# A change to a kernel

A Trainium2 kernel in Tile. Each change is traced through the code before it is run; then its result is given, and at the end why.

## The inputs

From the reference program:

~~~python
D_MODEL = 2048
BATCH = 1
SEQ = 512
DEPTH = 1
GRID_W = 64
CTX_LEN = 256
FOURIER_GROUPS = 4
FOURIER_GROUP_W = 128
FOURIER_W = FOURIER_GROUPS * FOURIER_GROUP_W
MLA_HEADS = 8
Q_RANK = 512
KV_RANK = 256
QK_NOPE = 128
QK_ROPE = 64
QK_HEAD = QK_NOPE + QK_ROPE
V_HEAD = 128
ROPE_THETA = 10000.0
AXIS_PAIRS = QK_ROPE // 4
Q_BLOCK = 128
CONV_W = 512
CONV_K = 3
N_BRANCH = 3
D_FF = ((8 * D_MODEL // 3 + 255) // 256) * 256
N_MOD = 6
RMS_EPS = 1e-6
OFF_F = 0
OFF_CQ = OFF_F + FOURIER_W
OFF_CKV = OFF_CQ + Q_RANK
OFF_KR = OFF_CKV + KV_RANK
OFF_CX = OFF_KR + QK_ROPE
OFF_CB = OFF_CX + CONV_W
OFF_CC = OFF_CB + CONV_W
OFF_G = OFF_CC + CONV_W
N_IN = OFF_G + N_BRANCH * D_MODEL
kernel_name = "hybrid_fourier_mla_shortconv_dit"
_first_inputs = setup_inputs
_narrow_inputs = setup_inputs
~~~

The reference program's inputs, by name, type and shape:

~~~text
x: float32 [1, 512, 2048]
c: float32 [1, 2048]
ctx: float32 [1, 256, 2048]
c_ctx: float32 [2048]
w_ada: float32 [1, 2048, 12288]
b_ada: float32 [1, 12288]
norm_mix: float32 [1, 2048]
norm_ffn: float32 [1, 2048]
w_in: float32 [1, 2048, 9024]
b_gate: float32 [1, 6144]
q_a_norm: float32 [1, 512]
kv_a_norm: float32 [1, 256]
w_uq: float32 [1, 512, 1536]
w_ukv: float32 [1, 256, 2048]
q_norm: float32 [1, 192]
k_norm: float32 [1, 192]
w_f_out: float32 [1, 512, 2048]
w_mla_out: float32 [1, 1024, 2048]
conv_w: float32 [1, 3, 512]
w_conv_out: float32 [1, 512, 2048]
w_out: float32 [1, 2048, 2048]
w_ffn_gate: float32 [1, 2048, 5632]
w_ffn_up: float32 [1, 2048, 5632]
w_ffn_down: float32 [1, 5632, 2048]
~~~

## The kernel

This version passes the check below. Parts that the changes do not touch are left out, as marked.

~~~python
import math
from contextlib import ExitStack
import concourse.bass as bass
import concourse.tile as tile
from concourse import mybir
from concourse.masks import make_identity
from concourse._compat import with_exitstack
F32 = mybir.dt.float32
F32R = mybir.dt.float32r
BF16 = mybir.dt.bfloat16
AF = mybir.ActivationFunctionType
ALU = mybir.AluOpType
AX = mybir.AxisListType
PS = bass.MemoryType.PSUM
DR = bass.MemoryType.DRAM
P = 128
T = 512
D = 2048
KT = D // P
NCTX = 256
DFF = 5632
H = 8
NOPE = 128
ROPE = 64
KEYS = T + NCTX
OFF_CQ, OFF_CKV, OFF_CX, OFF_CB, OFF_CC, OFF_G = 512, 1024, 1344, 1856, 2368, 2880
EPS = 1e-6
@with_exitstack
def hybrid_block(ctx: ExitStack, tc: tile.TileContext, I, out):
# ... lines 30 to 32 left out
    w_uq, w_ukv = I["w_uq"][0], I["w_ukv"][0]
    const = ctx.enter_context(tc.tile_pool(name="const", bufs=1))
    tmp = ctx.enter_context(tc.tile_pool(name="tmp", bufs=3))
    small = ctx.enter_context(tc.tile_pool(name="small", bufs=2))
    ypool = ctx.enter_context(tc.tile_pool(name="ypool", bufs=8))
    dram = ctx.enter_context(tc.tile_pool(name="dram", bufs=1, space=DR))
    padr = ctx.enter_context(tc.tile_pool(name="padr", bufs=1, side="right"))
    for pool, n in ((const, 56), (padr, 56)):
        pad = pool.tile([P, n], F32, name="pad")
        nc.gpsimd.memset(pad, 0.0)
    def t2(name="t2"):
        return tmp.tile([P, 512], F32, tag="t2", name=name)
    def yt(name, dt):
        return ypool.tile([P, 2, 512], dt, tag="yt", name=name)
    def tk(t):
        return slice(t * P, (t + 1) * P)
    def split_load(src, a, n):
        raw = stage.tile([P, a, n], F32, tag="raw", name="raw")
        nc.sync.dma_start(raw, src)
        hi = stage.tile([P, a, n], F32R, tag="whi", name="whi")
        lo = stage.tile([P, a, n], F32R, tag="wlo", name="wlo")
        nc.scalar.copy(hi, raw)
        nc.vector.tensor_tensor(lo, raw, hi.bitcast(F32), op=sub)
        return hi, lo
    def wblk(w, k0, nk, c0, n):
        return split_load(w[k0 * P:(k0 + nk) * P, c0:c0 + n].rearrange("(k p) n -> p k n", p=P), nk, n)
    def mm3(ps, a, b, start, stop):
        nc.tensor.matmul(ps, a[0], b[0], start=start, stop=False)
        nc.tensor.matmul(ps, a[1], b[0], start=False, stop=False)
        nc.tensor.matmul(ps, a[0], b[1], start=False, stop=stop)
    def split_to(hi, lo, src):
        nc.scalar.copy(hi, src)
        nc.vector.tensor_tensor(lo, src, hi.bitcast(F32), op=sub)
    ident = const.tile([P, P], F32, name="ident")
    make_identity(nc, ident)
    ones = const.tile([P, P], F32, name="ones")
    nc.vector.memset(ones, 1.0)
    mhalf = const.tile([P, 8], F32, name="mhalf")
    nc.vector.memset(mhalf, -0.5)
    cols = const.tile([P, P], F32, name="cols")
    cols2 = const.tile([P, P], F32, name="cols2")
    C_C, C_CC, C_NM, C_NF, C_BG, C_QA, C_KVA, C_QN, C_KN = 0, 16, 32, 48, 64, 112, 116, 118, 119
    C2_BA, C2_CW = 0, 96
    def rsq(dst, v):
        nc.gpsimd.tensor_tensor(dst, v, mhalf[:, :v.shape[-1]], op=ALU.pow)
    silc = const.tile([P, 32], F32, name="silc")
    modc = const.tile([P, 4, 16], F32, name="modc")
    a2 = const.tile([P, 16], F32, name="a2")
    AL = const.tile([P, KT, 2], F32, name="AL")
    SH = const.tile([P, KT, 2], F32, name="SH")
    gqk = const.tile([P, 1], F32, name="gqk")
    st_q = const.tile([P, 4], F32, name="st_q")
    rcq = const.tile([P, 4], F32, name="rcq")
    rcq2 = const.tile([P, 4], F32, name="rcq2")
    st_kv = const.tile([P, 6], F32, name="st_kv")
    rkv = const.tile([P, 6], F32, name="rkv")
    rkv2 = const.tile([P, 6], F32, name="rkv2")
    krss = const.tile([P, 6], F32, name="krss")
    krot = const.tile([P, 6, ROPE], F32, name="krot")
    spx = [dram.tile([P, 2, 512], F32, name=f"spx{i}") for i in range(8)]
    spa = [dram.tile([P, 512], F32, name=f"spa{i}") for i in range(KT)]
    spg = [dram.tile([P, 512], F32, name=f"spg{i}") for i in range(KT)]
    spn = [[dram.tile([P, 2, 512], F32, name=f"spn{c}_{i}") for i in range(8)] for c in range(3)]
    spf = [dram.tile([P, 4, 256], F32, name=f"spf{i}") for i in range(DFF // 256)]
    actx = ExitStack()
    actp = actx.enter_context(tc.tile_pool(name="act1", bufs=16, reuse_waits="tile"))
    stage = actx.enter_context(tc.tile_pool(name="stage1", bufs=3, reuse_waits="tile"))
    sx = ExitStack()
    spool = sx.enter_context(tc.tile_pool(name="spool", bufs=6, reuse_waits="tile"))
    rx = ExitStack()
    rawpool = rx.enter_context(tc.tile_pool(name="rawpool", bufs=5, side="right", reuse_waits="tile"))
    psx = ExitStack()
    psp = psx.enter_context(tc.tile_pool(name="ps0", bufs=5, space=PS, reuse_waits="tile"))
    def bank(tag, name, bufs):
        return psp.tile([P, 512], F32, tag=tag, name=name, bufs=bufs)
    def act(name, dt):
        return actp.tile([P, 2, 512], dt, tag="act", name=name)
    order = ExitStack()
    order.enter_context(tc.manual_schedule(engines={mybir.EngineType.SP}))
    xs = small.tile([P, 4, 2], F32, name="xs", bufs=1)
    xT = [yt(f"xT{i}", F32) for i in range(8)]
    def load_tok(src, nt, half, ss, poolf):
        r = []
        for t in range(nt):
            x = poolf()
            nc.sync.dma_start(x, src[t * P:(t + 1) * P, half * 1024:(half + 1) * 1024])
            r.append(x)
        tok_stats(r, half, ss)
        return r
    def tok_stats(r, half, ss):
        for t, x in enumerate(r):
            junk = tmp.tile([P, 1024], BF16, tag="junk", name="junk", bufs=1)
            nc.scalar.activation(junk, x, AF.Square, accum_out=ss[:, t, half:half + 1])
    xr_ = [load_tok(I["x"][0], 4, 0, xs, lambda: spool.tile([P, 1024], F32, tag="s", name="xtok")),
           load_tok(I["x"][0], 4, 1, xs, lambda: actp.tile([P, 1024], F32, tag="act", name="xtok"))]
    rows = t2("rows")
    rows2 = t2("rows2")
    def load_rows(dst, r0, ap, n):
        (nc.scalar if dst is rows else nc.gpsimd).dma_start(dst[r0:r0 + n, :P], ap)
# ... lines 132 to 142 left out
    def x_tr(half):
        r = xr_[half]
        for k in range(8):
            kt = half * 8 + k
            pt = bank("tp", "ptx", 2)
            for t in range(4):
                nc.tensor.transpose(pt[:, t * P:(t + 1) * P], r[t][:, k * P:(k + 1) * P], ident)
            if half == 0 or k % 2 == 0:
                nc.vector.tensor_copy(xT[kt // 2][:, kt % 2], pt)
            else:
                nc.scalar.copy(xT[kt // 2][:, kt % 2], pt)
# ... lines 154 to 162 left out
    cst = [actp.tile([P, 8, P], F32R, tag="act", name=f"cst{i}") for i in range(2)]
# ... lines 164 to 170 left out
    def bcast_rows(dst, rs, n):
        pt = bank("tp", "ptb", 2)
        for t in range(n):
            dg = small.tile([P, P], F32, tag="dg", name="dg", bufs=2)
            nc.vector.tensor_scalar(dg, ident, rs[:, t:t + 1], None, op0=mul)
            nc.tensor.matmul(pt[:, t * P:(t + 1) * P], ones, dg, start=True, stop=True)
        nc.vector.tensor_copy(dst, pt[:, :n * P])
    def row_rstd(ss, n, width):
        ms = small.tile([P, 8], F32, tag="ms", name="ms")
        nc.vector.tensor_tensor(ms[:, :n], ss[:, :, 0], ss[:, :, 1], op=add)
        nc.vector.tensor_scalar(ms[:, :n], ms[:, :n], 1.0 / width, EPS, op0=mul, op1=add)
        rs = small.tile([P, 8], F32, tag="rs", name="rs")
        rsq(rs[:, :n], ms[:, :n])
        return rs
    rbc = spool.tile([P, 512], F32, tag="rbc", name="rbc", bufs=1)
# ... lines 186 to 190 left out
    rbc_c = spool.tile([P, NCTX], F32, tag="rbcc", name="rbc_c", bufs=1)
    POOL_UNITS = (0, 2, 4)
    fps = [bank("ps", f"fps{t}", 5) for t in range(4)]
    fq = []
    def f_step(n=1):
        for _ in range(n):
            if fq:
                c, j, t, fw = fq.pop(0)
                mm3(fps[t], (hh[c][:, j, tk(t)], hl[c][:, j, tk(t)]), fw,
                    c == 0 and j == 0, c == 7 and j == 1)
    for c in range(8):
        gv = bank("gv", "gv", 1) if c % 2 else bank("ps", "gv", 5)
        late = []
        for k2 in range(8):
            if k2 % 2:
                raw = stage.tile([P, 2, 2, 256], F32, tag="raw", name="raws")
            else:
                raw = rawpool.tile([P, 2, 2, 256], F32, tag="raws", name="raws", bufs=4)
# ... lines 209 to 212 left out
            hi = stage.tile([P, 2, 512], F32R, tag="whi", name="whi")
            lo = stage.tile([P, 2, 512], F32R, tag="wlo", name="wlo")
# ... lines 215 to 233 left out
        gs = small.tile([P, 4, 2, 2], F32, tag="gs", name="gs")
        nc.vector.tensor_copy(gs.rearrange("p a b c -> p (a b c)"), pt[:, :16])
        g2 = small.tile([P, 4, 2], F32, tag="g2", name="g2")
# ... lines 237 to 252 left out
        rawf = stage.tile([P, 2, 512], F32, tag="raw", name="rawf")
        nc.sync.dma_start(rawf, w_in[2 * c * P:2 * (c + 1) * P, 0:512].rearrange("(k p) n -> p k n", p=P))
        for j in range(2):
            fhi = rawpool.tile([P, 512], F32R, tag="fhi", name="fhi", bufs=3)
            flo = rawpool.tile([P, 512], F32R, tag="flo", name="flo", bufs=3)
# ... lines 258 to 260 left out
    Fh = [spool.tile([P, 2, 512], F32R, tag="s", name=f"Fh{i}") for i in range(2)]
    Fl = [spool.tile([P, 2, 512], F32R, tag="s", name=f"Fl{i}") for i in range(2)]
    for t in range(4):
        split_to(Fh[t // 2][:, t % 2], Fl[t // 2][:, t % 2], fps[t])
    def hk(kt, sl=slice(None)):
        return hh[kt // 2][:, kt % 2, sl], hl[kt // 2][:, kt % 2, sl]
    mod_steps = []
    mod_acc = [None]
    def mod_step(b, kt):
        raw = rpool_m.tile([P, 1024], F32, tag="mraw", name="mraw")
        nc.sync.dma_start(raw, w_ada[kt * P:(kt + 1) * P, 2 * D + b * 1024:2 * D + (b + 1) * 1024])
        if kt == 0:
            mod_acc[0] = apool.tile([P, 1024], F32, tag="macc", name="macc", bufs=1)
# ... lines 274 to 276 left out
        if kt == KT - 1:
            acc = mod_acc[0]
            pt = bank("tp", "ptm", 2)
            hi = stage.tile([P, 2, 512], F32R, tag="whi", name="mhi")
            lo = stage.tile([P, 2, 512], F32R, tag="wlo", name="mlo")
# ... lines 282 to 290 left out
            m, k0 = b // 2, (b % 2) * 8
            nc.vector.tensor_tensor(modc[:, m, k0:k0 + 8].rearrange("p (i j) -> p j i", i=2),
                                    pc[:, :8].rearrange("p (j i) -> p j i", i=2),
                                    cols2[:, C2_BA + 32 + b * 8:C2_BA + 40 + b * 8].rearrange("p (i j) -> p j i", i=2), op=add)
    for b in range(8):
        for kt in range(KT):
            mod_steps.append((b, kt))
    def mods(n=1):
        for _ in range(n):
            if mod_steps:
                mod_step(*mod_steps.pop(0))
    rx.close()
    cqx = ExitStack()
    cqp = cqx.enter_context(tc.tile_pool(name="cqp", bufs=4, side="right", reuse_waits="tile"))
    cqr = [spool.tile([P, 2, 512], F32, tag="s", name=f"cqr{i}") for i in range(2)]
    ctok = [[None, None], [None, None]]
    cqps = [bank("ps", f"cqp{t}", 5) for t in range(4)]
    for k2 in range(8):
        w = wblk(w_in, 2 * k2, 2, OFF_CQ, 512)
        nc.sync.dma_start(spx[k2], xT[k2])
        if 2 <= k2 < 6:
            i, t = (k2 - 2) // 2, k2 % 2
            ctok[i][t] = ypool.tile([P, 1024], F32, tag="yt", name="ctok")
            nc.sync.dma_start(ctok[i][t], I["ctx"][0][tk(t), i * 1024:(i + 1) * 1024])
        for j in range(2):
            kt = 2 * k2 + j
            for t in range(4):
                mm3(cqps[t], hk(kt, tk(t)), (w[0][:, j], w[1][:, j]), kt == 0, kt == KT - 1)
    for t in range(4):
        junk = tmp.tile([P, 1024], BF16, tag="junk", name="junk", bufs=1)
# ... lines 321 to 325 left out
    cqT = [[cqp.tile([P, 512], F32R, tag="cq3", name=f"cqT{j}{s}", bufs=8) for s in range(2)] for j in range(4)]
    for j in range(4):
# ... lines 328 to 332 left out
        nc.vector.scalar_tensor_tensor(cqT[j][1], pt, g, cqT[j][0].bitcast(F32), op0=mul, op1=sub)
    order.close()
    cs = small.tile([P, 2, 2], F32, name="cs", bufs=1)
    for half in range(2):
        tok_stats(ctok[half], half, cs)
    bcast_rows(rbc_c, row_rstd(cs, 2, D), 2)
    for q in range(4):
        hch[q] = ypool.tile([P, 4, NCTX], F32R, tag="yt", name=f"hch{q}")
        hcl[q] = ypool.tile([P, 4, NCTX], F32R, tag="yt", name=f"hcl{q}")
# ... lines 342 to 356 left out
    for k2 in range(8):
        w = wblk(w_in, 2 * k2, 2, OFF_CKV, 320)
        for j in range(2):
            kt = 2 * k2 + j
            ww = (w[0][:, j], w[1][:, j])
            for t in range(6):
                lhs = hk(kt, tk(t)) if t < 4 else (hch[kt // 4][:, kt % 4, tk(t - 4)], hcl[kt // 4][:, kt % 4, tk(t - 4)])
                mm3(kvp[t][:, :320], lhs, ww, kt == 0, kt == KT - 1)
    kvr = [spool.tile([P, 3, 320], F32, tag="s", name=f"kvr{i}") for i in range(2)]
    for t in range(6):
        junk = tmp.tile([P, 1024], BF16, tag="junk", name="junk", bufs=1)
        nc.scalar.activation(junk[:, :256], kvp[t][:, :256], AF.Square, accum_out=st_kv[:, t:t + 1])
        nc.scalar.activation(junk[:, :64], kvp[t][:, 256:320], AF.Square, accum_out=krss[:, t:t + 1])
        nc.vector.tensor_copy(kvr[t // 3][:, t % 3], kvp[t][:, :320])
    psx.close()
    psx = ExitStack()
    psp = psx.enter_context(tc.tile_pool(name="ps1", bufs=6, space=PS, reuse_waits="tile"))
    gx = ExitStack()
    gpool = gx.enter_context(tc.tile_pool(name="gpool", bufs=8, side="right", reuse_waits="tile"))
    nc.vector.tensor_scalar(st_kv, st_kv, 1.0 / 256, EPS, op0=mul, op1=add)
# ... lines 377 to 379 left out
    def rope_tables(pool, gain, name):
        cs = t2("rcs")[:, :256].rearrange("p (t s f) -> p t s f", t=4, s=2)
        nc.sync.dma_start(cs, I["rope"].rearrange("(t p) (s f) -> p t s f", p=P, s=2))
        gb = const.tile([P, ROPE], F32, name="gb" + name)
        nc.sync.dma_start(gb, gain[0, NOPE:].partition_broadcast(P))
        C = pool.tile([P, 4, ROPE], F32, tag="C" + name, name="C" + name, bufs=1)
        S = pool.tile([P, 4, ROPE], F32, tag="S" + name, name="S" + name, bufs=1)
        g1 = gb[:, 0:32].unsqueeze(1).broadcast_to([P, 4, 32])
        g2 = gb[:, 32:64].unsqueeze(1).broadcast_to([P, 4, 32])
        nc.vector.tensor_tensor(C[:, :, :32], cs[:, :, 0], g1, op=mul)
        nc.vector.tensor_tensor(C[:, :, 32:], cs[:, :, 0], g2, op=mul)
        nc.vector.scalar_tensor_tensor(S[:, :, :32], cs[:, :, 1], -1.0, g2, op0=mul, op1=mul)
        nc.vector.tensor_tensor(S[:, :, 32:], cs[:, :, 1], g1, op=mul)
        return C, S, gb
    Ck, Sk, gk = rope_tables(gpool, I["k_norm"], "k")
    for t in range(6):
        kr = kvr[t // 3][:, t % 3, 256:320]
        if t < 4:
            a = small.tile([P, 2, ROPE], F32, tag="ra", name="ra")
            b = small.tile([P, 2, ROPE], F32, tag="rb", name="rb")
# ... lines 400 to 402 left out
            nc.vector.tensor_tensor(krot[:, t], a[:, 0], b[:, 0], op=add)
        else:
            nc.vector.tensor_tensor(krot[:, t], kr, gk, op=mul)
    ckvT = [[cqp.tile([P, KEYS], F32R, tag="cq2", name=f"ckvT{j}{s}", bufs=4) for s in range(2)] for j in range(2)]
# ... lines 407 to 416 left out
    TH = T // 2 + 2
    G = [ypool.tile([P, 2, 2, 272], F32R, tag="yt", name=f"G{g}")[:, :, :, :TH] for g in range(4)]
    for tr in range(2):
# ... lines 420 to 427 left out
        for g in range(4):
            split_to(G[g][:, 0, tr], G[g][:, 1, tr], gp[g][:, :TH])
    dc = split_load(I["dft_c"].rearrange("s p n -> p s n"), 2, P)
    fTh = [yt(f"fTh{i}", F32R) for i in range(2)]
    fTl = [yt(f"fTl{i}", F32R) for i in range(2)]
    for g in range(4):
# ... lines 434 to 441 left out
        nc.vector.tensor_tensor(f[:, 257:512], sa[:, 255:0:-1], pb[:, 255:0:-1], op=add)
        split_to(fTh[g // 2][:, g % 2], fTl[g // 2][:, g % 2], f)
    gx.close()
    sx.close()
    rmx = ExitStack()
    rpool_m = rmx.enter_context(tc.tile_pool(name="mraw", bufs=3, reuse_waits="tile"))
    kv0p = cqx.enter_context(tc.tile_pool(name="kv0p", bufs=2, side="right", reuse_waits="tile"))
    ax = ExitStack()
    apool = ax.enter_context(tc.tile_pool(name="apool", bufs=2, side="right", reuse_waits="tile"))
    sel = apool.tile([P, 2, P], F32R, tag="sel", bufs=1, name="sel")
    nc.gpsimd.memset(sel.bitcast(F32), 0.0)
    for i in range(2):
        nc.scalar.copy(sel[:, i, i:i + 1], ones[:, :1])
    def proj_pair(w, c0, nkt, rhs, name, side=0):
        pp = [bank("ps", name, 6) for _ in range(2)]
        for k0 in range(0, nkt, 4):
            ww = wblk(w, k0, 4, c0, 256)
            mods(side)
            for k in range(4):
                kt = k0 + k
                for n in range(2):
                    mm3(pp[n], (ww[0][:, k, tk(n)], ww[1][:, k, tk(n)]), rhs(kt), kt == 0, kt == nkt - 1)
        return pp
    vTh = [yt(f"vTh{i}", F32R) for i in range(2)]
    vTl = [yt(f"vTl{i}", F32R) for i in range(2)]
    for i in range(2):
# ... lines 468 to 470 left out
        for n in range(2):
            ct = 2 * i + n
            wv = [cols2[:, C2_CW + 4 * k + ct:C2_CW + 4 * k + ct + 1] for k in range(3)]
            uu = apool.tile([P, 512], F32, tag="cu", name="cu", bufs=2)
            yy = apool.tile([P, 512], F32, tag="cy", name="cy", bufs=2)
# ... lines 476 to 479 left out
            nc.vector.scalar_tensor_tensor(yy[:, :511], uu[:, 1:], wv[2], yy[:, :511], op0=mul, op1=add)
            ys.append(yy)
        cb = proj_pair(w_in, OFF_CB + 256 * i, KT, hk, "pcb", 1)
        for n in range(2):
            nc.vector.tensor_tensor(ys[n], ys[n], cb[n], op=mul)
            split_to(vTh[i][:, n], vTl[i][:, n], ys[n])
    def fk(kt):
        return fTh[kt // 2][:, kt % 2], fTl[kt // 2][:, kt % 2]
    def vk(kt):
        return vTh[kt // 2][:, kt % 2], vTl[kt // 2][:, kt % 2]
    def gate(b, j, n, pp):
        s = apool.tile([P, 512], F32, tag="sg", name="sg", bufs=4)
        nc.scalar.activation(s, pp, AF.Sigmoid, bias=cols[:, C_BG + b * 16 + 2 * j + n:C_BG + b * 16 + 2 * j + n + 1])
        return s
    for j in range(8):
        c0 = 256 * j
        g0 = proj_pair(w_in, OFF_G + c0, KT, hk, "pg0", 1)
        s0 = [gate(0, j, n, g0[n]) for n in range(2)]
        yf = proj_pair(I["w_f_out"][0], c0, 4, fk, "pyf", 1)
        for n in range(2):
            nc.vector.tensor_tensor(s0[n], s0[n], yf[n], op=mul)
        g2_ = proj_pair(w_in, OFF_G + 2 * D + c0, KT, hk, "pg2", 1)
        s2 = [gate(2, j, n, g2_[n]) for n in range(2)]
        yc = proj_pair(I["w_conv_out"][0], c0, 4, vk, "pyc")
        for n in range(2):
            nc.vector.tensor_tensor(s2[n], s2[n], yc[n], op=mul)
            nc.gpsimd.tensor_tensor(s0[n], s0[n], s2[n], op=add)
            nc.sync.dma_start(spa[2 * j + n], s0[n])
        g1 = proj_pair(w_in, OFF_G + D + c0, KT, hk, "pg1", 1)
        for n in range(2):
            s1 = gate(1, j, n, g1[n])
            nc.sync.dma_start(spg[2 * j + n], s1)
    mods(200)
    raw = stage.tile([P, 2, 512], F32, tag="raw", name="raw")
    nc.sync.dma_start(raw, w_ukv[:, :512].rearrange("(k p) n -> p k n", p=P))
    kv0 = [kv0p.tile([P, 2, 512], F32R, tag="kv0", name=f"kv0{s}", bufs=2) for s in range(2)]
    split_to(kv0[0], kv0[1], raw)
    ax.close()
    rmx.close()
    actx.close()
    psx.close()
    bx = ExitStack()
    bpool = bx.enter_context(tc.tile_pool(name="bpool", bufs=4, reuse_waits="tile"))
    stage = bx.enter_context(tc.tile_pool(name="stageb", bufs=2, reuse_waits="tile"))
    rpool = bx.enter_context(tc.tile_pool(name="rpool", bufs=2, side="right", reuse_waits="tile"))
    psx = ExitStack()
    psp = psx.enter_context(tc.tile_pool(name="ps2", bufs=2, space=PS, reuse_waits="tile"))
    Cq, Sq, _ = rope_tables(rpool, I["q_norm"], "q")
    heads, attn = {}, []
    def prep(hp):
        kT = [bpool.tile([P, 4, KEYS], F32R, tag="kT", name=f"kT{s}") for s in range(2)]
        vv = [[bpool.tile([P, 3, 2, P], F32R, tag="vh", name=f"vh{u}"),
               kv0p.tile([P, 3, 2, P], F32R, tag="kv0", name=f"vl{u}", bufs=2) if hp == H // 2 - 1
               else ypool.tile([P, 3, 2, P], F32R, tag="yt", name=f"vl{u}")] for u in range(2)]
        qT = [bpool.tile([P, 4 - 2 * s, 512], F32R, tag=f"qT{s}", name=f"qT{s}", bufs=2) for s in range(2)]
        sq = small.tile([P, 4, 2], F32, tag="sq", name="sq")
        qsc = small.tile([P, 4, 2], F32, tag="qsc", name="qsc")
        heads[hp] = (qT, kT, vv, qsc)
        W = {}
        def kv_mm(t):
            if t == 0:
                W["kv"] = kv0 if hp == 0 else wblk(w_ukv, 0, 2, hp * 512, 512)
            kvw = W["kv"]
            if hp == 0 and t % 2:
                ps = psp.tile([P, 2, 512], F32, tag="sc", name="kvps", bufs=2)[:, 0]
            else:
                ps = bank("mm", "kvps", 2)
            for kt in range(2):
                mm3(ps, (ckvT[kt][0][:, tk(t)], ckvT[kt][1][:, tk(t)]), (kvw[0][:, kt], kvw[1][:, kt]), kt == 0, kt == 1)
            p3 = ps.rearrange("p (h s d) -> p h s d", h=2, s=2)
            ss = small.tile([P, 2], F32, tag="kss", name="kss")
            junk = tmp.tile([P, 1024], BF16, tag="junk", name="junk", bufs=1)
            for h in range(2):
                nc.scalar.activation(junk[:, :P], p3[:, h, 0], AF.Square, accum_out=ss[:, h:h + 1])
            nc.gpsimd.tensor_scalar(ss, ss, rkv2[:, t:t + 1], krss[:, t:t + 1], op0=mul, op1=add)
            rk = small.tile([P, 2], F32, tag="rk", name="rk")
            rsq(rk, ss)
            vh, vl = vv[t // 3][0][:, t % 3], vv[t // 3][1][:, t % 3]
            nc.scalar.activation(vh, p3[:, :, 1], AF.Copy, scale=rkv[:, t:t + 1])
            nc.vector.scalar_tensor_tensor(vl, p3[:, :, 1], rkv[:, t:t + 1], vh.bitcast(F32), op0=mul, op1=sub)
            kn = small.tile([P, 2], F32, tag="kn", name="kn")
            nc.gpsimd.tensor_scalar(kn, rk, rkv[:, t:t + 1], None, op0=mul)
            ks = t2("ks")
            for h in range(2):
                nc.scalar.activation(ks[:, tk(h)], p3[:, h, 0], AF.Copy, scale=kn[:, h:h + 1])
                nc.gpsimd.tensor_scalar(ks[:, 256 + P * h:256 + P * h + P].rearrange("p (u d) -> p u d", u=2),
                                        krot[:, t].unsqueeze(1).broadcast_to([P, 2, ROPE]), rk[:, h:h + 1], None, op0=mul)
            return ks
        def kv_tr(t, ks):
            pt = bank("tp", "ptk", 2)
            for i in range(4):
                nc.tensor.transpose(pt[:, tk(i)], ks[:, tk(i)], ident)
            pn = pt[:, :256].rearrange("p (a b) -> p a b", a=2)
            kh, kl = kT[0][:, :2, tk(t)], kT[1][:, :2, tk(t)]
            nc.scalar.activation(kh, pn, AF.Copy, scale=gqk)
            nc.vector.scalar_tensor_tensor(kl, pn, gqk, kh.bitcast(F32), op0=mul, op1=sub)
            split_to(kT[0][:, 2:, tk(t)], kT[1][:, 2:, tk(t)], pt[:, 256:].rearrange("p (a b) -> p a b", a=2))
        def q_mm(t):
            if t == 0:
                W["q"] = [wblk(w_uq, 2 * i, 2, hp * 384, 384) for i in range(2)]
            if hp == 0 and t % 2:
                ps = psp.tile([P, 2, 512], F32, tag="sc", name="qps", bufs=2)[:, 0]
            else:
                ps = bank("mm", "qps", 2)
            for kt in range(4):
                w = W["q"][kt // 2]
                mm3(ps[:, :384], (cqT[kt][0][:, tk(t)], cqT[kt][1][:, tk(t)]), (w[0][:, kt % 2], w[1][:, kt % 2]), kt == 0, kt == 3)
            p3 = ps[:, :384].rearrange("p (h d) -> p h d", h=2)
            junk = tmp.tile([P, 1024], BF16, tag="junk", name="junk", bufs=1)
            for h in range(2):
                nc.scalar.activation(junk[:, :192], p3[:, h], AF.Square, accum_out=sq[:, t, h:h + 1])
            qs = t2("qs")
            nc.scalar.copy(qs[:, :256].rearrange("p (h d) -> p h d", h=2), p3[:, :, :NOPE])
            ra = small.tile([P, 2, ROPE], F32, tag="ra", name="ra")
            rb = small.tile([P, 2, ROPE], F32, tag="rb", name="rb")
            x1, x2 = p3[:, :, 128:160], p3[:, :, 160:192]
            nc.vector.tensor_tensor(ra, p3[:, :, 128:192], Cq[:, t].unsqueeze(1).broadcast_to([P, 2, ROPE]), op=mul)
            nc.vector.tensor_tensor(rb[:, :, :32], x2, Sq[:, t, :32].unsqueeze(1).broadcast_to([P, 2, 32]), op=mul)
            nc.vector.tensor_tensor(rb[:, :, 32:], x1, Sq[:, t, 32:].unsqueeze(1).broadcast_to([P, 2, 32]), op=mul)
            nc.vector.tensor_tensor(qs[:, 256:].rearrange("p (h u d) -> p h u d", h=2, u=2),
                                    ra.unsqueeze(2).broadcast_to([P, 2, 2, ROPE]),
                                    rb.unsqueeze(2).broadcast_to([P, 2, 2, ROPE]), op=add)
            return qs
        def q_tr(t, qs):
            pt = bank("tp", "ptq", 2)
            for i in range(4):
                nc.tensor.transpose(pt[:, tk(i)], qs[:, tk(i)], ident)
            p4 = pt.rearrange("p (a b) -> p a b", a=4)
            nc.scalar.copy(qT[0][:, :, tk(t)], p4)
            nc.vector.tensor_tensor(qT[1][:, :, tk(t)], p4[:, :2], qT[0][:, :2, tk(t)].bitcast(F32), op=sub)
            nc.vector.tensor_tensor(qT[0][64:, 2:, tk(t)], p4[64:, 2:], qT[0][64:, 2:, tk(t)].bitcast(F32), op=sub)
            if t == 3:
                for u in range(4):
                    nc.vector.tensor_scalar(sq[:, u], sq[:, u], rcq2[:, u:u + 1], EPS, op0=mul, op1=add)
                rsq(qsc.rearrange("p a b -> p (a b)"), sq.rearrange("p a b -> p (a b)"))
                for u in range(4):
                    nc.vector.tensor_scalar(qsc[:, u], qsc[:, u], rcq[:, u:u + 1], 192.0 ** -0.5, op0=mul, op1=mul)
        prev = None
        for mmf, trf, n in ((kv_mm, kv_tr, 6), (q_mm, q_tr, 4)):
            for t in range(n):
                r = mmf(t)
                if prev is not None:
                    prev[0](*prev[1:])
                prev = (trf, t, r)
                yield
        prev[0](*prev[1:])
        yield
    def scores(i):
        hp, h, qt = i // 8, i // 4 % 2, i % 4
        qT, kT, vv, qsc = heads[hp]
        sc = psp.tile([P, 2, 512], F32, tag="sc", name="sc", bufs=2)
        for half in range(2):
            ksl = slice(384 * half, 384 * half + 384)
            o = sc[:, half, :384]
            mm3(o, (qT[0][:, h, tk(qt)], qT[1][:, h, tk(qt)]), (kT[0][:, h, ksl], kT[1][:, h, ksl]), True, False)
            for s in range(2):
                nc.tensor.matmul(o, qT[0][:, 2 + h, tk(qt)], kT[s][:, 2 + h, ksl], start=False, stop=s == 1)
        s3 = sc[:, :, :384]
        mx = small.tile([P, 1], F32, tag="mx", name="mx")
        nc.vector.reduce_max(mx, s3, axis=AX.XY)
        nb = small.tile([P, 1], F32, tag="nb", name="nb")
        nc.vector.tensor_scalar(nb, mx, qsc[:, qt, h:h + 1], -1.0, op0=mul, op1=mul)
        pr = rpool.tile([P, 2, 384], F32, tag="pr", name="pr")
        sm = small.tile([P, 1], F32, tag="sm", name="sm")
        nc.scalar.activation(pr, s3, AF.Exp, bias=nb, scale=qsc[:, qt, h:h + 1], accum_out=sm)
        ri = small.tile([P, 1], F32, tag="ri", name="ri")
        nc.vector.reciprocal(ri, sm)
        nc.vector.tensor_scalar(pr, pr, ri, None, op0=mul)
        return pr
    def transp(i, pr, PT):
        for half in range(2):
            pt = bank("tp", "ptp", 2)
            for b in range(3):
                nc.tensor.transpose(pt[:, tk(b)], pr[:, half, tk(b)], ident)
            p3t = pt[:, :384].rearrange("p (a b) -> p a b", a=3)
            split_to(PT[half][0][:, :, tk(i % 2)], PT[half][1][:, :, tk(i % 2)], p3t)
    def weigh(i, PT):
        hp, h, qp = i // 8, i // 4 % 2, i % 4 // 2
        vv = heads[hp][2]
        if hp == len(attn):
            attn.append((yt(f"ath{hp}", F32R), yt(f"atl{hp}", F32R)))
        av = bank("mm", "avps", 2)
        for kt in range(6):
            v = vv[kt // 3]
            mm3(av[:, :256], (v[0][:, kt % 3, h], v[1][:, kt % 3, h]), (PT[kt // 3][0][:, kt % 3], PT[kt // 3][1][:, kt % 3]),
                kt == 0, kt == 5)
        o = slice(256 * qp, 256 * qp + 256)
        split_to(attn[hp][0][:, h, o], attn[hp][1][:, h, o], av[:, :256])
    for _ in prep(0):
        pass
    NI = 4 * H
    nxt = iter(())
    PTs = {}
    prs = {0: scores(0)}
    for i in range(NI):
        if i % 8 == 0 and i // 8 + 1 < H // 2:
            nxt = prep(i // 8 + 1)
        if i % 2 == 0:
            PTs[i // 2] = [[rpool.tile([P, 3, 256], F32R, tag=f"PT{s}", name=f"PT{s}", bufs=3) for s in range(2)]
                           for _ in range(2)]
        if i + 1 < NI:
            prs[i + 1] = scores(i + 1)
        if i % 2 == 0 and i > 0:
            weigh(i - 1, PTs.pop(i // 2 - 1))
        transp(i, prs.pop(i), PTs[i // 2])
        next(nxt, None)
        if i % 8 in (1,3,5,6):
            next(nxt, None)
    weigh(NI - 1, PTs.pop(NI // 2 - 1))
    psx.close()
    bx.close()
    cqx.close()
    act2x = ExitStack()
    actp = act2x.enter_context(tc.tile_pool(name="act2", bufs=16, reuse_waits="tile"))
    stage = act2x.enter_context(tc.tile_pool(name="stage2", bufs=3, reuse_waits="tile"))
    ex = ExitStack()
    ep = ex.enter_context(tc.tile_pool(name="ep1", bufs=2, side="right", reuse_waits="tile"))
    psx = ExitStack()
    psp = psx.enter_context(tc.tile_pool(name="ps3", bufs=6, space=PS, reuse_waits="tile"))
    def ak(kt):
        return attn[kt // 2][0][:, kt % 2], attn[kt // 2][1][:, kt % 2]
    mh, ml = [], []
    for j in range(8):
        mh.append(act(f"mh{j}", F32R))
        ml.append(act(f"ml{j}", F32R))
        ld = []
        for n in range(2):
            g = ep.tile([P, 512], F32, tag="lg", name="lg", bufs=4)
            a = ep.tile([P, 512], F32, tag="la", name="la", bufs=4)
            nc.sync.dma_start(g, spg[2 * j + n])
            nc.sync.dma_start(a, spa[2 * j + n])
            ld.append((g, a))
        ym = proj_pair(I["w_mla_out"][0], 256 * j, 8, ak, "pym")
        for n in range(2):
            g, a = ld[n]
            nc.vector.tensor_tensor(g, g, ym[n], op=mul)
            nc.gpsimd.tensor_tensor(a, a, g, op=add)
            split_to(mh[j][:, n], ml[j][:, n], a)
    def mk(kt):
        return mh[kt // 2][:, kt % 2], ml[kt // 2][:, kt % 2]
    ex.close()
    MS = (0, 3, 2, 5, 4, 6, 1)
    FO = (0, 2, 6, 4, 3, 1, 5)
    wg, wu, wd = I["w_ffn_gate"][0], I["w_ffn_up"][0], I["w_ffn_down"][0]
    NP = DFF // 256
    CH = ((0, 8), (8, 8), (16, 6))
    wx = ExitStack()
    wpool = wx.enter_context(tc.tile_pool(name="wforms", bufs=3, side="right", reuse_waits="tile"))
    raws, forms = {}, {}
    seq = [[("u" if w else "g", j, "h", (wg, wu)[w], 0, 8) for w in (0, 1)] for j in range(NP)]
    seq = [seq[0]] + [[b] for p in seq[1:] for b in p]
    for q, (p0, n_p) in enumerate(CH):
        seq += [[(q, j, q, wd, 2 * p0, n_p)] for j in range(8)]
    G = []
    for bs in seq:
        G += [(b, c) for c in range(bs[0][5] // 2) for b in bs]
    PL = 12
    def is_plain(i):
        return i < PL or G[i][0][0] not in ("g", "u")
    def load_w(i):
        if i < len(G):
            (_, j, _, w, r0, _), c = G[i]
            r0 = (r0 + 4 * c) * P
            raws[i] = wpool.tile([P, 2, 4, P], F32, tag="raw", name="raw", bufs=2)
            nc.sync.dma_start(raws[i].rearrange("p u (b q) n -> p (u b) (q n)", b=2),
                              w[r0:r0 + 4 * P, 256 * j:256 * j + 256].rearrange("(k p) n -> p k n", p=P))
    def form_w(i):
        if i < len(G):
            r = raws.pop(i)
            hi = wpool.tile([P, 2, 7, P], F32R, tag="fhi", name="whi")
            lo = wpool.tile([P, 2, 7, P], F32R, tag="flo", name="wlo")
            forms[i] = (hi, lo)
            if is_plain(i):
                split_to(hi[:, :, 0:4], lo[:, :, 0:4], r)
                return
            f = wpool.tile([P, 2, 4, P], F32, tag="wsum", name="wsum", bufs=2)
            nc.gpsimd.tensor_tensor(f[:, :, 0:2], r[:, :, 1:3], r[:, :, 3:4].broadcast_to([P, 2, 2, P]), op=add)
            nc.gpsimd.tensor_tensor(f[:, :, 2], f[:, :, 0], r[:, :, 2], op=add)
            nc.gpsimd.tensor_tensor(f[:, :, 3], f[:, :, 2], r[:, :, 0], op=add)
            split_to(hi[:, :, 0:3], lo[:, :, 0:3], r[:, :, 0:3])
            split_to(hi[:, :, 3:7], lo[:, :, 3:7], f)
    ex = ExitStack()
    ep = ex.enter_context(tc.tile_pool(name="ep2", bufs=2, side="right", reuse_waits="tile"))
    xa = [None] * 8
    sqa = ep.tile([P, 512], F32, tag="sqa", name="sqa", bufs=1)
    nc.vector.scalar_tensor_tensor(a2, modc[:, 2], 1.0, cols[:, C_NF:C_NF + 16], op0=add, op1=mul)
    pms = bank("tp", "pms", 2)
    def mk(kt):
        return mh[kt // 2][:, kt % 2], ml[kt // 2][:, kt % 2]
    def sumsq(s, start, stop):
        for t in range(4):
            nc.tensor.matmul(pms[:, t:t + 1], s[:, tk(t)], ones[:, :1], start=start and t == 0, stop=stop and t == 3)
    order = ExitStack()
    for j in range(8):
        xr = ep.tile([P, 2, 512], F32, tag="xr", name="xr", bufs=1)
        nc.sync.dma_start(xr, spx[j])
        if j == 7:
            sumsq(sqa, True, False)
        po = proj_pair(I["w_out"][0], 256 * j, KT, mk, "pwo")
        xn = ep.tile([P, 2, 512], F32, tag="xn", name="xn", bufs=1)
        xa[j] = yt(f"xa{j}", F32)
        if j == 7:
            order.enter_context(tc.manual_schedule())
            load_w(3)
            load_w(4)
        for n in range(2):
            kt = 2 * j + n
            nc.vector.scalar_tensor_tensor(xn[:, n], po[n], modc[:, 0, kt:kt + 1], xr[:, n], op0=mul, op1=add)
            if kt == 0:
                nc.scalar.activation(sqa, xn[:, n], AF.Square)
            else:
                s = t2("sq2")
                nc.scalar.activation(s, xn[:, n], AF.Square)
                if j < 7:
                    nc.gpsimd.tensor_tensor(sqa, sqa, s, op=add)
                else:
                    sumsq(s, False, n == 1)
        for n in range(2):
            nc.scalar.activation(xa[j][:, n], xn[:, n], AF.Copy, scale=a2[:, 2 * j + n:2 * j + n + 1])
        nc.sync.dma_start(spn[0][j], xn)
        if j in (3, 4, 5):
            load_w(j - 3)
            form_w(j - 3)
    ms = small.tile([P, 8], F32, tag="ms", name="ms")
    nc.vector.tensor_scalar(ms[:, :4], pms[:, :4], 1.0 / D, EPS, op0=mul, op1=add)
    rs = small.tile([P, 8], F32, tag="rs", name="rs")
    rsq(rs[:, :4], ms[:, :4])
    rb2 = bank("tp", "ptb", 2)
    for t in range(4):
        dg = ep.tile([P, P], F32, tag="dg2", name="dg2", bufs=4)
        nc.vector.tensor_scalar(dg, ident, rs[:, t:t + 1], None, op0=mul)
        nc.tensor.matmul(rb2[:, tk(t)], ones, dg, start=True, stop=True)
    rbs = tmp.tile([P, 512], F32, tag="junk", name="rbs", bufs=1)
    def norm(c, rb):
        h = xa[c]
        if c == 0:
            for j in range(2):
                nc.vector.tensor_tensor(h[:, j], h[:, j], rb, op=mul)
        else:
            nc.vector.tensor_tensor(h, h, rb.unsqueeze(1).broadcast_to([P, 2, 512]), op=mul)
        for j in range(2):
            nc.scalar.activation(h[:, j], h[:, j], AF.Identity, bias=modc[:, 1, 2 * c + j:2 * c + j + 1])
    norm(0, rb2)
    nc.scalar.copy(rbs, rb2)
    ex.close()
    psx.close()
    act2x.close()
    mx_ = ExitStack()
    mpool = mx_.enter_context(tc.tile_pool(name="mpool", bufs=8, reuse_waits="tile"))
    psx = ExitStack()
    psp = psx.enter_context(tc.tile_pool(name="ps4", bufs=2, space=PS, reuse_waits="tile"))
    mv, arr = {}, {}
    def load_a(q, p):
        arr[q, p] = yt("araw", F32).rearrange("p a (b n) -> p (a b) n", b=2)
        nc.sync.dma_start(arr[q, p], spf[CH[q][0] + p])
    def form_a(q, p):
        m = mv[q, p] = mpool.tile([P, 2, 7, 256], F32R, tag="mv", name=f"mv{p}")
        split_to(m[:, 0, 0:4], m[:, 1, 0:4], arr.pop((q, p)))
    def form_h(p):
        b = xa[p].rearrange("p k (h t) -> p (k h) t", h=2)
        m = mv["h", p] = mpool.tile([P, 2, 7, 256], F32R, tag="mv", name=f"mv{p}")
        if p == 0:
            for j in range(2):
                split_to(m[:, 0, 2 * j:2 * j + 2], m[:, 1, 2 * j:2 * j + 2], b[:, 2 * j:2 * j + 2])
        else:
            split_to(m[:, 0, 0:4], m[:, 1, 0:4], b)
        if p < 6:
            norm(p + 2, rbs)
    def form_hs(p):
        b = xa[p].rearrange("p k (h t) -> p (k h) t", h=2)
        m = mv["h", p]
        ta = t2("ta").rearrange("p (a n) -> p a n", a=2)
        tb = t2("tb")[:, :256]
        nc.gpsimd.tensor_tensor(ta, b[:, 3:4].broadcast_to([P, 2, 256]), b[:, 1:3], op=sub)
        nc.vector.tensor_tensor(tb, b[:, 1], ta[:, 1], op=sub)
        nc.vector.tensor_tensor(b[:, 0], b[:, 0], tb, op=sub)
        split_to(m[:, 0, 4:6], m[:, 1, 4:6], ta)
        split_to(m[:, 0, 6], m[:, 1, 6], tb)
    def form_h0(p):
        b = xa[p].rearrange("p k (h t) -> p (k h) t", h=2)
        split_to(mv["h", p][:, 0, 3], mv["h", p][:, 1, 3], b[:, 0])
    def plain(sp, hi, lo, q, c, n_p):
        for u in range(2):
            m = mv[q, 2 * c + u]
            for k in range(2):
                for n in range(2):
                    w = 2 * k + n
                    mm3(sp[:, 2 * n:2 * n + 2].rearrange("p a n -> p (a n)"), (hi[:, u, w], lo[:, u, w]),
                        [m[:, x, 2 * k:2 * k + 2].rearrange("p a n -> p (a n)") for x in range(2)],
                        c + u + k == 0, 2 * c + u + 1 == n_p and k == 1)
    def products(sp, hi, lo, q, c, n_p):
        for u in range(2):
            m = mv[q, 2 * c + u]
            first, last = c + u == 0, 2 * c + u == n_p - 1
            for f in FO:
                o = sp[:, f]
                nc.tensor.matmul(o, hi[:, u, f], m[:, 0, MS[f]], start=first and f % 2 == 0, stop=False, skip_group_check=True)
                nc.tensor.matmul(o, lo[:, u, f], m[:, 0, MS[f]], start=False, stop=False, skip_group_check=True)
                nc.tensor.matmul(o, hi[:, u, f], m[:, 1, MS[f]], start=False, stop=last, skip_group_check=True)
    def recombine(sp, out):
        wk = yt("wk", F32).rearrange("p a (b n) -> p (a b) n", b=2)
        nc.scalar.copy(wk[:, 0], sp[:, 2])
        nc.vector.tensor_tensor(wk[:, 1], sp[:, 5], wk[:, 0], op=sub)
        nc.vector.tensor_tensor(wk[:, 2:4], sp[:, 3:5], wk[:, 1:2].broadcast_to([P, 2, 256]), op=add)
        nc.vector.tensor_tensor(out[:, 0], sp[:, 0], wk[:, 0], op=add)
        nc.vector.tensor_tensor(out[:, 1], sp[:, 6], wk[:, 2], op=sub)
        nc.vector.tensor_tensor(out[:, 2], sp[:, 1], wk[:, 3], op=add)
        nc.vector.tensor_tensor(out[:, 3], sp[:, 4], wk[:, 2], op=add)
    halves = {}
    def load_x(kind, j):
        xds[j] = yt("xd", F32)
        nc.sync.dma_start(xds[j], spn[kind][j])
    def close_block(kind, j, sp, last):
        pl = sp[:, 0:4]
        if kind in ("g", "u"):
            if kind == "u" and j == 0:
                o = pl
            elif kind == "g" and j == 0:
                o = wpool.tile([P, 2, 4, P], F32, tag="wsum", name="fo", bufs=2).rearrange("p u q n -> p (u q n)") \
                    .rearrange("p (a n) -> p a n", a=4)
                nc.scalar.activation(o, pl, AF.Silu)
            else:
                o = yt("fo", F32).rearrange("p a (b n) -> p (a b) n", b=2)
                if (kind, j) == ("g", 1):
                    nc.scalar.activation(o, pl, AF.Silu)
                else:
                    recombine(sp, o)
                    yield
                    if kind == "g":
                        nc.scalar.activation(o, o, AF.Silu)
            if kind == "g":
                halves[j] = o
            else:
                g = halves.pop(j)
                (nc.gpsimd if j else nc.vector).tensor_tensor(g, g, o, op=mul)
                nc.sync.dma_start(spf[j], g)
            return
        xd = xds.pop(j)
        po = pl.rearrange("p (a b) n -> p a (b n)", b=2)
# ... lines 919 to 938 left out
    def at(i, *w):
        beside.setdefault(i, []).append(w)
# ... lines 941 to 955 left out
    for i, (b, c) in enumerate(G):
# ... lines 957 to 964 left out
        if c == 0:
            sps[b[:2]] = psp.tile([P, 8, 256], F32, tag="sp", name="pf" + {"g": "g", "u": "u"}.get(b[0], "d"))
# ... lines 967 to 976 left out
        for _ in x:
# ... lines 978 to 982 left out
_INS = ["x", "c", "ctx", "c_ctx", "w_ada", "b_ada", "norm_mix", "norm_ffn", "w_in", "b_gate", "q_a_norm", "kv_a_norm",
        "w_uq", "w_ukv", "q_norm", "k_norm", "w_f_out", "w_mla_out", "conv_w", "w_conv_out", "w_out",
        "w_ffn_gate", "w_ffn_up", "w_ffn_down"]
def _tables():
    import numpy as np
    t = np.arange(T)
    inv = (np.float32(10000.0) ** (-np.arange(16, dtype=np.float32) / np.float32(16))).astype(np.float32)
    ang = np.concatenate([(t // 64)[:, None].astype(np.float32) * inv, (t % 64)[:, None].astype(np.float32) * inv], axis=1)
    rope = np.concatenate([np.cos(ang), np.sin(ang)], axis=1).astype(np.float32)
    a = 2 * np.pi * ((t[:, None] * np.arange(T // 2 + 2)[None]) % T) / T
    dft_t = np.stack([np.cos(a), np.sin(a)]).astype(np.float32)
    n = np.arange(P)
    b = 2 * np.pi * ((n[:, None] * n[None]) % P) / P
    dft_c = (np.stack([np.cos(b), np.sin(b)]) / math.sqrt(T * P)).astype(np.float32)
    return {"rope": rope, "dft_t": dft_t, "dft_c": dft_c}
def kernel(**inputs):
# ... lines 999 to 1007 left out
    for name, v in given.items():
        a = _np.ascontiguousarray(v)
        arrays[f"in_{name}_dram"] = a
        aps[name] = nc.dram_tensor(f"in_{name}_dram", a.shape, _mybir.dt.from_np(a.dtype), kind="ExternalInput").ap()
    o = nc.dram_tensor("out_0_dram", (T, D), _mybir.dt.from_np(_np.dtype("float32")), kind="ExternalOutput").ap()
# ... lines 1013 to 1017 left out
~~~

## The check

Each version is built for the chip and then run in the instruction-level simulator with its race detector on. The run must end, and the outputs must be finite and agree with the reference within bounds. A version can fail by a data race, a semaphore race, a deadlock, NaN or inf, wrong values, a read of memory that it has not written, or a refusal by the build. The simulator fills memory that was never written with NaN and refuses most reads of bytes that still belong to an earlier tile. Tile gives a tile its slot at its first write; tiles of one tag take their slots in the order in which the code first writes them, while other ready work may be reordered; a deadlock over slots is found when the kernel is built.

## Change 1, to the kernel above

~~~diff
--- before.py
+++ after.py
@@ -527,6 +527,19 @@
     Cq, Sq, _ = rope_tables(rpool, I["q_norm"], "q")
     heads, attn = {}, []
     def prep(hp):
+        W = {}
+        def raw_load(w, k0, c0, n):
+            raw = stage.tile([P, 2, n], F32, tag="raw", name="raw")
+            nc.sync.dma_start(raw, w[k0 * P:(k0 + 2) * P, c0:c0 + n].rearrange("(k p) n -> p k n", p=P))
+            return raw
+        def split_raw(raw, n):
+            hi = stage.tile([P, 2, n], F32R, tag="whi", name="whi")
+            lo = stage.tile([P, 2, n], F32R, tag="wlo", name="wlo")
+            split_to(hi, lo, raw)
+            return hi, lo
+        R = {} if hp == 0 else {"kv": raw_load(w_ukv, 0, hp * 512, 512)}
+        R[0] = raw_load(w_uq, 0, hp * 384, 384)
+        yield
         kT = [bpool.tile([P, 4, KEYS], F32R, tag="kT", name=f"kT{s}") for s in range(2)]
         vv = [[bpool.tile([P, 3, 2, P], F32R, tag="vh", name=f"vh{u}"),
                kv0p.tile([P, 3, 2, P], F32R, tag="kv0", name=f"vl{u}", bufs=2) if hp == H // 2 - 1
@@ -535,10 +548,7 @@
         sq = small.tile([P, 4, 2], F32, tag="sq", name="sq")
         qsc = small.tile([P, 4, 2], F32, tag="qsc", name="qsc")
         heads[hp] = (qT, kT, vv, qsc)
-        W = {}
         def kv_mm(t):
-            if t == 0:
-                W["kv"] = kv0 if hp == 0 else wblk(w_ukv, 0, 2, hp * 512, 512)
             kvw = W["kv"]
             if hp == 0 and t % 2:
                 ps = psp.tile([P, 2, 512], F32, tag="sc", name="kvps", bufs=2)[:, 0]
@@ -559,6 +569,8 @@
             nc.vector.scalar_tensor_tensor(vl, p3[:, :, 1], rkv[:, t:t + 1], vh.bitcast(F32), op0=mul, op1=sub)
             kn = small.tile([P, 2], F32, tag="kn", name="kn")
             nc.gpsimd.tensor_scalar(kn, rk, rkv[:, t:t + 1], None, op0=mul)
+            return t, p3, rk, kn
+        def kv_scale(t, p3, rk, kn):
             ks = t2("ks")
             for h in range(2):
                 nc.scalar.activation(ks[:, tk(h)], p3[:, h, 0], AF.Copy, scale=kn[:, h:h + 1])
@@ -575,8 +587,6 @@
             nc.vector.scalar_tensor_tensor(kl, pn, gqk, kh.bitcast(F32), op0=mul, op1=sub)
             split_to(kT[0][:, 2:, tk(t)], kT[1][:, 2:, tk(t)], pt[:, 256:].rearrange("p (a b) -> p a b", a=2))
         def q_mm(t):
-            if t == 0:
-                W["q"] = [wblk(w_uq, 2 * i, 2, hp * 384, 384) for i in range(2)]
             if hp == 0 and t % 2:
                 ps = psp.tile([P, 2, 512], F32, tag="sc", name="qps", bufs=2)[:, 0]
             else:
@@ -614,16 +624,35 @@
                 rsq(qsc.rearrange("p a b -> p (a b)"), sq.rearrange("p a b -> p (a b)"))
                 for u in range(4):
                     nc.vector.tensor_scalar(qsc[:, u], qsc[:, u], rcq[:, u:u + 1], 192.0 ** -0.5, op0=mul, op1=mul)
+        W["kv"] = kv0 if hp == 0 else split_raw(R["kv"], 512)
+        yield
         prev = None
-        for mmf, trf, n in ((kv_mm, kv_tr, 6), (q_mm, q_tr, 4)):
-            for t in range(n):
-                r = mmf(t)
-                if prev is not None:
-                    prev[0](*prev[1:])
-                prev = (trf, t, r)
-                yield
-        prev[0](*prev[1:])
-        yield
+        for t in range(6):
+            if prev is not None:
+                ks = kv_scale(*prev)
+            yield
+            new = kv_mm(t)
+            if prev is not None:
+                kv_tr(t - 1, ks)
+            prev = new
+            if t == 4:
+                W["q"] = [split_raw(R[0], 384)]
+            if t == 5:
+                R[1] = raw_load(w_uq, 2, hp * 384, 384)
+            yield
+        for t in range(4):
+            if t == 0:
+                ks = kv_scale(*prev)
+                W["q"].append(split_raw(R[1], 384))
+            yield
+            new = q_mm(t)
+            if t == 0:
+                kv_tr(5, ks)
+            else:
+                q_tr(t - 1, prev)
+            prev = new
+            yield
+        q_tr(3, prev)
     def scores(i):
         hp, h, qt = i // 8, i // 4 % 2, i % 4
         qT, kT, vv, qsc = heads[hp]
@@ -642,6 +671,8 @@
         pr = rpool.tile([P, 2, 384], F32, tag="pr", name="pr")
         sm = small.tile([P, 1], F32, tag="sm", name="sm")
         nc.scalar.activation(pr, s3, AF.Exp, bias=nb, scale=qsc[:, qt, h:h + 1], accum_out=sm)
+        return pr, sm
+    def divide(pr, sm):
         ri = small.tile([P, 1], F32, tag="ri", name="ri")
         nc.vector.reciprocal(ri, sm)
         nc.vector.tensor_scalar(pr, pr, ri, None, op0=mul)
@@ -668,24 +699,30 @@
     for _ in prep(0):
         pass
     NI = 4 * H
-    nxt = iter(())
+    nxt = prep(1)
+    next(nxt)
     PTs = {}
-    prs = {0: scores(0)}
+    order = ExitStack()
+    order.enter_context(tc.manual_schedule())
+    prs = {0: divide(*scores(0))}
     for i in range(NI):
-        if i % 8 == 0 and i // 8 + 1 < H // 2:
-            nxt = prep(i // 8 + 1)
         if i % 2 == 0:
             PTs[i // 2] = [[rpool.tile([P, 3, 256], F32R, tag=f"PT{s}", name=f"PT{s}", bufs=3) for s in range(2)]
                            for _ in range(2)]
-        if i + 1 < NI:
-            prs[i + 1] = scores(i + 1)
+        ahead = scores(i + 1) if i + 1 < NI else None
         if i % 2 == 0 and i > 0:
             weigh(i - 1, PTs.pop(i // 2 - 1))
+        next(nxt, None)
         transp(i, prs.pop(i), PTs[i // 2])
-        next(nxt, None)
-        if i % 8 in (1,3,5,6):
+        for _ in range(3 if i % 8 in (1, 3, 5, 6) else 1):
             next(nxt, None)
+        if i % 8 == 7 and i // 8 + 2 < H // 2:
+            nxt = prep(i // 8 + 2)
+            next(nxt)
+        if ahead:
+            prs[i + 1] = divide(*ahead)
     weigh(NI - 1, PTs.pop(NI // 2 - 1))
+    order.close()
     psx.close()
     bx.close()
     cqx.close()
~~~

### Trace

1. The hunks in order.
- prep head: adds `raw_load`, `split_raw`, dict `R`, early `nc.sync` loads into tag `raw` and a yield. The stage pool has bufs=2 and tags raw, whi and wlo.
- `W = {}` moves up, and the kv weight split leaves `kv_mm`.
- `kv_mm` is cut in two: `return t, p3, rk, kn`, then a new `kv_scale` that writes `ks`. This touches PSUM tag mm (or sc for hp 0) and small tags rk and kn.
- `q_mm` loses its weight load.
- The driver of prep is rewritten with more yields, with splits at t==4 and q t==0.
- `scores` returns `pr, sm`; a new `divide` holds the reciprocal and multiply.
- Main loop: `prep(1)` starts early, `manual_schedule()` covers all engines, the count and place of `next` change, and `divide` moves to the end of the trip.

2. Does each prep finish before its heads are read? The yields are 1 (after the loads), 1 (after the kv split), 6×2 and 4×2, so 22; call 23 runs `q_tr(3, prev)`. Call 1 is made at creation. Local trips give 2,4,2,4,2,4,4,2 calls, since each trip has one call and then 3 or 1. After local trips 0 to 6 that is 22, so 23 with the creation call. `q_tr(3)` and the `qsc` work are therefore traced in trip 6, and `scores(8)` opens trip 7. The fit is exact. `prep(2)` is created at the end of trip 7 and `prep(3)` at the end of trip 15; at i=23 the test `i // 8 + 2 < H // 2` is 4 < 4, false. `scores(16)` and `scores(24)` meet the same count.

3. Are the values handed on under the right names? In t=0 of the kv loop `prev` is None and only `kv_mm(0)` runs. At t=1, `ks = kv_scale(*prev)` unpacks (0, p3, rk, kn), and `kv_tr(t - 1, ks)` writes column block 0. After t=5, `prev` is the tuple of 5; q t=0 scales it and calls `kv_tr(5, ks)`. From q t=1, `q_tr(t - 1, prev)` receives qs, and the last call takes t=3. All six kT blocks and four qT blocks are written. `heads[hp]` is set on call 2, before any reader.

4. Is there a slot cycle on the weights? For hp≥1, raw holds kv (slot a) and R[0] (slot b). Call 2 splits kv, which frees a. At t==4, `split_raw(R[0], 384)` frees b and takes the second whi/wlo slot. At t==5, `R[1]` loads with both raw slots free. At q t==0, `split_raw(R[1], 384)` needs the whi slot of kv, whose last readers are the matmuls of `kv_mm(5)`, already traced. The next prep loads its raws after R[1] was split, and its kv split follows `q_mm(3)` of the former prep. For hp 0, kv is `kv0`, so only R[0] and R[1] use raw. Every needed release lies earlier in the code.

5. Does the longer life of p3 block tag mm (two banks)? `kv_mm(t)` leaves its bank to be read by `kv_scale(t)` on the following call. Between them at most one `weigh` can come, since `weigh` runs on even trips and each trip makes at least two calls. So at most one kv bank and one `av` bank are live, and `av` is freed inside `weigh`. `kv_scale` precedes the next `kv_mm`. In `prep(0)`, odd t hold an sc tile until their own scale; `scores(0)` comes after. Banks: mm 2, tp 2, sc 2×2, eight in all, unchanged. PSUM reads in `kv_scale` are by `nc.scalar`; its gpsimd line reads `krot` and `rk` in SBUF. The Trainium skill bars GpSimd from PSUM, and nothing here sends it there.

6. Do pr and sm stay within two slots? In trip i, `scores(i + 1)` writes pr(i+1) while pr(i) awaits `transp(i)`: two live. pr(i−1) was read in the previous trip. `sm` of i+1 is held until `divide(*ahead)` at the end of that trip, and the next `scores` follows. `transp(i, prs.pop(i), ...)` reads what the previous trip divided, and `divide` still ends in the retained `return pr`. The last trip has `ahead` None.

7. PT has bufs=3 per tag and two tiles per tag for each pair. The tile calls at even i take no slot. `weigh(i - 1)` reads the old two before `transp(i)` first writes the new ones. In the fixed order the old pair is thus released in time, and the third buffer covers the rest.

8. Long-lived tags under the fixed order. vh (4 slots): `kv_mm(0)` of prep 2 is call 4, trip 9; the last reader of hp 0 values is `weigh(7)` in trip 8. For prep 3 it is trip 17 against `weigh(15)` in trip 16. kT (4): the first write for hp 2 is in `kv_tr(0)`, after trip 9, and `scores(7)` was traced in trip 6. qT and qsc (2) are rewritten later still. yt (8): vl2_0 in trip 9, ath1/atl1 in trip 10, and vl2_1 (`kv_mm(3)`, call 10) in trip 11, with vl1 and ath0/atl0 live, make 8, as vl0 ended in trip 8. Trip 18 adds ath2/atl2 after vl1 ended in trip 16; trip 26 adds the last pair after vl2 ended in trip 24. Prep 3 puts vl into kv0p, whose `kv0` tiles had their last use in `prep(0)`.

9. tmp tag t2 has three slots. ks(5) and qs(0) overlap once, then two qs at most. rk and kn have one tile live at each `kv_mm`. The junk tag is used within single calls.

10. Can the fixed order of all engines stall otherwise? Each in-order engine waits only for instructions or releases traced earlier: the exp of i+1 follows its reduce and `nb`, the PE's `weigh` follows the splits of earlier trips, and the SP loads wait on splits already traced. `order.close()` comes before the pools close; the name `order` was closed before and is made anew later.

11. Are two engines kept apart in one bank and against stale reads? The moved reads of p3 remain tile accesses and are tracked, with dependencies matmul → Square → scale. The Trainium skill warns that same-engine program order does not make a read after write safe on VectorE; `divide` reads `ri` as a scalar right after writing it, but both are tracked tiles, as is `sm` from ScalarE. No hand semaphores are added.

12. Space and operands: raw, whi and wlo keep 2×512 fp32 as the largest shape, with no new tag. `w_uq` rows 0–255 and 256–511 are covered by k0 = 0 and 2, matching `W["q"][kt // 2]`.

13. Weighing: no fault was found. The riskiest access is `scores(8)` at the head of trip 7, reading qT, kT and qsc; it is closed by `range(3 if i % 8 in (1, 3, 5, 6) else 1)`, which makes call 23 fall in trip 6. The second is the whi slot for R[1], closed by `kv_mm(5)` preceding it. The forecast is that it passes; the residue lies in how the builder combines the full manual region with reordered work around it.

Verdict before the run: it passes the check (chance of passing: 86 in 100).

### Result

The version passed the check. It also gave the right result on a Trainium2 chip.

## Why change 1 passed

A near version read memory that it had not written, or went out of bounds:

~~~text
RuntimeError: Attempt to read data for sbuf tensor qsc_8097 (id: 1230) accessed memory that's uninitialized
~~~

From that version to this one (the hunks that bear on the fault; 3 others are left out):

~~~diff
--- before.py
+++ after.py
@@ -653,7 +653,5 @@
             prev = new
             yield
-        yield
         q_tr(3, prev)
-        yield
     def scores(i):
         hp, h, qt = i // 8, i // 4 % 2, i % 4
@@ -702,5 +700,6 @@
         pass
     NI = 4 * H
-    nxt = iter(())
+    nxt = prep(1)
+    next(nxt)
     PTs = {}
     order = ExitStack()
@@ -708,6 +707,4 @@
     prs = {0: divide(*scores(0))}
     for i in range(NI):
-        if i % 8 == 0 and i // 8 + 1 < H // 2:
-            nxt = prep(i // 8 + 1)
         if i % 2 == 0:
             PTs[i // 2] = [[rpool.tile([P, 3, 256], F32R, tag=f"PT{s}", name=f"PT{s}", bufs=3) for s in range(2)]
@@ -720,4 +717,7 @@
         for _ in range(3 if i % 8 in (1, 3, 5, 6) else 1):
             next(nxt, None)
+        if i % 8 == 7 and i // 8 + 2 < H // 2:
+            nxt = prep(i // 8 + 2)
+            next(nxt)
         if ahead:
             prs[i + 1] = divide(*ahead)
~~~

The weakest place is the count of generator calls. `qsc` is written only inside `q_tr` at `t == 3`, and `scores(8)` at the head of trip 7 reads `qsc[:, qt, h:h + 1]` for `nb`. Decisive rule, from the code: call 23 of `prep` must be made by trip 6.

The printed `prep` has 22 yields (1 + 1 + 12 + 8), so call 23 runs `q_tr(3, prev)`. `nxt = prep(1)` with `next(nxt)` spends call 1 before the loop. Trips 0 to 6 make 2+4+2+4+2+4+4 = 22 calls, so call 23 is the last of trip 6, with none to spare. `prep(2)` and `prep(3)` repeat this after their `next(nxt)` in trips 7 and 15.

The near version created `prep` inside trips 0, 8 and 16 with no early call and kept a bare `yield` before `q_tr(3, prev)`. There `q_tr(3)` was call 24, and trips 0 to 7 make exactly 24, so it came at the end of trip 7, after `scores(8)`. That gives the message on `qsc_8097`; the tile is named, and the read in `scores(8)` is the likely one. Either the early call alone or the dropped yield alone would leave `q_tr(3)` in trip 7 (not run).

The trace in hindsight. The forecast was right. Step 2 decided it: 22 yields, call 23, 22 calls in trips 0 to 6. The near version's `qsc` message confirms that this count is the sensitive place.

Step 8 is false in one place: "the first write for hp 2 is in `kv_tr(0)`, after trip 9". `kv_tr(0)` runs in call 6, and trip 9 makes calls 4 to 7, so it is in trip 9; `scores(7)` in trip 6 still precedes it.

The doubt in step 13 about the builder and the manual region is settled by the build, and the reported chip run agrees.

To carry over. When a generator's steps are interleaved with a loop by counted `next` calls, count the yields and the calls made before the trip that first reads its last product, including calls made at creation.
